# A change to a kernel

A Trainium2 kernel in raw Bass. Each change is traced through the code before it is run; then its result is given, and at the end why.

## The inputs

From the reference program:

~~~python
D_MODEL = 2048
BATCH = 1
SEQ = 512
DEPTH = 2
DEC_BATCH = 1
DEC_SEQ = 32
PAST_LEN = 256
CHUNK = 64
QBLOCK = 128
HEAD_DIM = 128
GROUP_W = D_MODEL // 4
H_FOX = GROUP_W // HEAD_DIM
H_BAND = GROUP_W // HEAD_DIM
H_SWA_Q = GROUP_W // HEAD_DIM
H_SWA_KV = H_SWA_Q // 2
H_MEM = 4
MEM_HD = GROUP_W // H_MEM
N_MEM = 256
BAND_PREV = 8
BAND_CTX = BAND_PREV * CHUNK
SWA_WINDOW = 128
SWA_PREV = SWA_WINDOW // CHUNK
REL_CLIP = 128
ROPE_THETA = 10000.0
LN_EPS = 1e-5
FORGET_BIAS_INIT = 3.0
NEG_INF = -1e30
ALPHA = (2 * DEPTH) ** 0.25
BETA = (8 * DEPTH) ** -0.25
FOX_W = H_FOX * HEAD_DIM
BAND_W = H_BAND * HEAD_DIM
SWA_Q_W = H_SWA_Q * HEAD_DIM
SWA_KV_W = H_SWA_KV * HEAD_DIM
MEM_W = H_MEM * MEM_HD
IN_SIZES = (FOX_W, FOX_W, FOX_W, H_FOX, BAND_W, BAND_W, BAND_W, SWA_Q_W, SWA_KV_W, SWA_KV_W, MEM_W, D_MODEL)
IN_TOTAL = sum(IN_SIZES)
kernel_name = 'hybrid_streaming_encoder_step'
~~~

The reference program's inputs, by name, type and shape:

~~~text
x_prompt: float32 [1, 512, 2048]
x_sample: float32 [1, 32, 2048]
cache_fox_k: float32 [2, 1, 256, 4, 128]
cache_fox_v: float32 [2, 1, 256, 4, 128]
cache_fox_logf: float32 [2, 1, 256, 4]
cache_band_k: float32 [2, 1, 256, 4, 128]
cache_band_v: float32 [2, 1, 256, 4, 128]
cache_swa_k: float32 [2, 1, 128, 2, 128]
cache_swa_v: float32 [2, 1, 128, 2, 128]
cache_mem_k: float32 [2, 1, 256, 4, 128]
cache_mem_v: float32 [2, 1, 256, 4, 128]
mem_prompt: float32 [1, 256, 2048]
ln_in_g: float32 [2048]
ln_in_b: float32 [2048]
w_in: float32 [2, 2048, 6660]
b_f: float32 [2, 4]
rel_bias: float32 [2, 4, 257]
sinks: float32 [2, 4]
w_mem_kv: float32 [2, 2048, 1024]
w_out: float32 [2, 2048, 2048]
ln_g: float32 [2, 2048]
ln_b: float32 [2, 2048]
~~~

## The kernel

This version passes the check below. Parts that the changes do not touch are left out, as marked.

~~~python
from contextlib import ExitStack
from itertools import count
import concourse.bass as bass
from concourse import mybir
ALU = mybir.AluOpType
ACT = mybir.ActivationFunctionType
F32 = mybir.dt.float32
F32R = mybir.dt.float32r
AX_X = mybir.AxisListType.X
P = 128
DM = 2048
KC = DM // P
SEQ, DEC, PAST = 512, 32, 256
TOK = SEQ + DEC
HALF = TOK // 2
DEPTH = 2
NMEM = 256
# ... lines 18 to 21 left out
EPS = 1e-5
SCALE = HD ** -0.5
NEG = -1e30
RELW = SEQ + P
TILES = [(i * P, P) for i in range(SEQ // P)] + [(SEQ, DEC)]
NT = len(TILES)
MEM_TILES = 2 * GH
HEAD_TILES = 4
PLAIN_TILES = 2
# ... lines 31 to 34 left out
O_ROWS = P_ROWS + PAIR_TILES * PAIRS
WT = O_ROWS + KC
FIRST_TILES = MEM_TILES + PLAIN_TILES
# ... lines 38 to 40 left out
LT = O0 + 2 * KC
KS = KC // 2
UPPER, LOWER = slice(0, KS), slice(KS, KC)
# ... lines 44 to 54 left out
Q_SPLITS = 3 * GH
class Group:
    def __init__(self, blocks, cached, own, place, sink=False):
        self.blocks, self.cached, self.own, self.place, self.sink = blocks, cached, own, place, sink
        self.width = [P * len(b) for b in blocks] + [P * cached + own]
        self.at = [sum(w + 1 for w in self.width[:i]) for i in range(NT)]
        self.order = [i for _, _, i in place]
CAUSAL = [list(range(i + 1)) for i in range(4)]
FOX = Group(CAUSAL, 2, DEC, [(1, 0, 2), (1, 384, 0), (2, 0, 1), (0, 0, 3), (3, 0, 4)])
BAND = Group(CAUSAL, 2, DEC, [(1, 0, 2), (1, 384, 0), (2, 0, 1), (0, 0, 3), (3, 0, 4)])
SWA = Group([[0], [0, 1], [1, 2], [2, 3]], 1, DEC, [(0, 0, 1), (0, 256, 2), (1, 0, 3), (1, 256, 0), (2, 0, 4)], sink=True)
MEM = Group([[0, 1]] * 4, 2, 0, [(0, 0, 0), (0, 256, 1), (1, 0, 2), (1, 256, 3), (2, 0, 4)])
SW = sum(w + 1 for w in FOX.width)
PTW = 10 * P + 3 * DEC
PE_PLAN = [
    [("mem", 0), ("mem", 1), ("mem", 2), ("mem", 3), ("mem", 4), ("mem", 5), ("mv", 4), ("mem", 6), ("mv", 5),
# ... lines 71 to 90 stand in the diff
     ("w", 6), ("mv", 6), ("w", 7), ("mv", 7), ("tokens", 0)]]
NG = 8
GC = KC // NG
NQ = 4
LAST_POOL = 3
# ... lines 96 to 127 left out
class Chain:
# ... lines 129 to 137 left out
    def link(self, ins):
        self.step(ins)
        self.wait()
def encoder_step(nc, wt, wff, bff, x_t, mem_t, fox_k, fox_v, fox_logf, band_k, band_v, swa_k, swa_v, mem_k, mem_v,
                 rel_pad, sinks, ln_gt, ln_bt, ident_d, causal_d, swa_mask_d, cos_d, sin_d,
                 y_o, fk_o, fv_o, fl_o, bk_o, bv_o, sk_o, sv_o, mk_o, mv_o):
    with ExitStack() as ctx:
        top = [nc.sbuf_base]
        top[0] += -top[0] % 64
        def sb_at(name, shape, off, dt=F32):
            return nc.alloc_sbuf_tensor_at(name, shape, dt, offset=off)
        def sb(name, shape, dt=F32):
# ... lines 150 to 152 left out
            off = top[0]
            top[0] += size + -size % 64
            return sb_at(name, shape, off, dt)
        def sem(name):
            return ctx.enter_context(nc.semaphore(name))
# ... lines 158 to 170 stand in the diff
        LNB = sb("LNB", [P, 5, TOK])
        ones = sb("ones", [P, P])
        arena = top[0]
        MTH = sb("MTH", [P, KC, NMEM], F32R)
        MTR = sb_at("MTR", [P, KC, NMEM], top[0])
        MTL = sb("MTL", [P, KC, NMEM], F32R)
        arena_end, top[0] = top[0], arena
        KT = sb("KT", [P, TOK])
        CU = sb("CU", [P, HALF])
        CS = sb("CS", [P, HALF])
        QT = sb("QT", [P, TOK])
        VT = sb("VT", [P, TOK])
# ... lines 183 to 186 left out
        S = sb("S", [P, SW])
# ... lines 188 to 191 left out
        BD = sb("BD", [P, TOK])
        OS = sb_at("OS", [P, TOK], top[0])
        cos = sb("cos", [P, TOK])
        assert top[0] <= arena_end, (top[0], arena_end)
        top[0] = arena_end
# ... lines 197 to 199 left out
        CL = sb_at("CL", [GH, PAST], top[0] + 16 * NMEM)
        top[0] += 16 * NMEM + 4 * PAST
        ident = sb("ident", [P, P])
        causal = sb("causal", [P, P])
        swam = sb("swam", [P, 2 * P])
        snk = sb("snk", [P, DEPTH * GH])
        gT = sb("gT", [P, (DEPTH + 1) * KC])
        bT = sb("bT", [P, (DEPTH + 1) * KC])
        bF = sb("bF", [GH, DEPTH])
        WFR = sb("WFR", [P, DEPTH * KC, GH])
# ... lines 210 to 214 left out
        XST = sb("XST", [P, 6, NT])
# ... lines 216 to 220 left out
        RSTD, NMR, VE, SCR = LNB[:, 0, :], LNB[:, 1, :], LNB[:, 3, :], LNB[:, 4, :]
# ... lines 222 to 229 left out
        s_const = sem("s_const")
        s_toep = sem("s_toep")
        s_turn = sem("s_turn")
        s_x = [sem(f"s_x{i}") for i in range(NT)]
        raw = [sem("raw0"), sem("raw1")]
# ... lines 235 to 245 left out
        o_x = sem("o_x")
# ... lines 247 to 250 left out
        lo = sem("lo")
# ... lines 252 to 259 left out
        x_turn = sem("x_turn")
        x_smp = sem("x_smp")
# ... lines 262 to 275 left out
        vr = sem("vr")
# ... lines 277 to 280 left out
        nx = sem("nx")
        to = sem("to")
        tf = sem("tf")
        xh = sem("xh")
# ... lines 285 to 301 left out
        ve = sem("ve")
# ... lines 303 to 354 left out
        def z2(slot):
            return GB[:, 2 * slot:2 * slot + 2, 0:HALF]
        def split2(t):
            return t.rearrange("p (h c) -> p h c", h=2)
        def half(h):
# ... lines 360 to 366 stand in the diff
        WHB, WLB = (t.rearrange("p s k m -> p (s k) m") for t in (WH[:, :, :, :], WL[:, :, :, :]))
        BACK = OY[:, UPPER, half(1)]
        def slot(p, name):
            return (len(BLOCKS) * (p % SW_PAIRS) + BLOCKS.index(name)) % SLOTS
        def weight_block(p, name):
            at = slice(KS * slot(p, name), KS * (slot(p, name) + 1))
            return WHB[:, at, :], WLB[:, at, :]
        def weight_source(name):
            s, rows = {"a11": (0, UPPER), "s1": (0, UPPER), "a12": (0, LOWER), "s4": (0, LOWER), "a21": (1, UPPER),
                       "s3": (1, UPPER), "s2": (1, UPPER), "a22": (1, LOWER)}[name]
            return WR[:, s, rows, :]
        def x_piece(name):
            rows, h = {"t3": (UPPER, 1), "t2": (UPPER, 0), "t1": (LOWER, 1), "t4": (LOWER, 0)}[name]
            hi_part = {"t3": TX[:, 0, :, :], "t2": TX[:, 1, :, :], "t1": XH[:, UPPER, half(1)],
                       "t4": XL[:, UPPER, half(1)]}[name]
            return OY[:, rows, half(h)], hi_part, TLOW[:, rows, half(h)]
        def gate_part(at):
            lead = at % GATE_STEP
            cols = WFF[:, at - lead:at - lead + GATE_STEP * KC].rearrange("p (k s) -> p k s", s=GATE_STEP)
# ... lines 386 to 391 stand in the diff
            held, = own(eng, count)
            eng.wait_ge(s_one, 1)
            eng.wait_ge(sem, held)
        @block.sync
        def _(sp):
            sp.dma_start(WR[:, 0, :, :], wt[0]).then_inc(raw[0], 16)
            for p in range(NQ):
                cs = slice(p * KC // NQ, (p + 1) * KC // NQ)
                sp.dma_start(MTR[:, cs, :], mem_t[:, cs, :]).then_inc(ld_mem[p], 16)
            def load_rows(i):
                t0, r = TILES[i]
                sp.dma_start(token_rows(i), x_t[t0:t0 + r, :]).then_inc(s_x[i], 16)
# ... lines 404 to 425 stand in the diff
                    for s in range(2):
                        sp.wait_ge(lo, m * 2 + (tile + s - 1))
                        sp.dma_start(WR[:, s, :, :], wt[m * 2 + (row + s)]).then_inc(raw[s], 16)
            def load_pair(l, i):
                p, row = l * SW_PAIRS + i, l * WT + H_ROWS + 2 * (i + 1)
                def load(s, rows, done):
                    sp.dma_start(WR[:, s, rows, :], wt[row + s][:, rows, :]).then_inc(done[s], 16)
                if i == 0:
                    sp.wait_ge(lo, l * LT + FIRST_TILES - 1)
                    load(0, UPPER, raw_u)
                    sp.wait_ge(lo, l * LT + FIRST_TILES)
                    load(1, UPPER, raw_u)
                    load(1, LOWER, raw_l)
                    load(0, LOWER, raw_l)
                    return
                sp.wait_ge(b_lo, made(p - 1, "s1"))
                load(0, UPPER, raw_u)
                sp.wait_ge(w_sum, summed_up(p - 1, "s4"))
                load(1, UPPER, raw_u)
                sp.wait_ge(b_lo, made(p - 1, "s4"))
                load(0, LOWER, raw_l)
# ... lines 447 to 453 stand in the diff
                    sp.wait_ge(b_lo, made((l + 1) * SW_PAIRS - 1, name))
                    sp.dma_start(WR[:, s, :, :], wt[l * WT + LAST_ROWS + s]).then_inc(raw[s], 16)
                for h in range(2):
                    load_weights(0, KC // 2, l * LT + O0 + h * KC, l * WT + O_ROWS)
            for g in LAST_STORES:
                cs = slice(g * GC, (g + 1) * GC)
                if g < NG - LAST_POOL:
                    sp.wait_ge(nx, KC * rounds(DEPTH, 1) + (g + 1) * GC)
                else:
                    sp.wait_ge(last_x, (g - NG + LAST_POOL + 1) * GC)
                sp.dma_start(y_o[cs, :, half(1)].rearrange("c p t -> p c t"), OY[:, cs, half(1)]).then_inc(o_x, 16)
            sp.wait_ge(o_x, 16 * NG * (2 * DEPTH + 1))
        @block.tensor
        def _(pe):
            def gemm_half(n, s, hf, free, hooks={}):
# ... lines 469 to 471 left out
                for i, (w, x) in enumerate(((WH, XH), (WL, XH), (WH, XL))):
                    if hf == 0 and i == 1:
                        pe.wait_ge(lo, n + 1)
# ... lines 475 to 483 left out
            def first_out_tiles(n, m, l, middle, between, mean):
# ... lines 485 to 498 left out
                for s in range(2):
                    pe.wait_ge(hi, n + s + 1)
                    pe.wait_ge(zf[s], m)
                    for i, (w, x) in passes:
                        if i == 1:
                            pe.wait_ge(lo, n + s + 1)
# ... lines 505 to 513 left out
            def out_tile(n, s, hf, free, split=None, middle=None):
# ... lines 515 to 517 left out
                for at, (i, k) in enumerate(order):
                    w, x = ((WH, XH), (WL, XH), (WH, XL))[i]
                    if at == KC - 1:
                        pe.wait_ge(lo, n + 1)
# ... lines 522 to 685 left out
            def late_head(l, j):
                u, kl, vu = l * HEADS + 2 * GH + 4 * j, l * K_LOADS + 2 * GH + 3 * j, l * V_UNITS + 2 * GH + j
                dm, q = l * GH + 2 * j, 4 * j
                def own_probs():
                    turn_probs(SWA, u)
                    pe.wait_ge(c_out, taken(late_pair(l, j, 1), "c12"))
# ... lines 692 to 710 left out
                pe.wait_ge(c_out, taken(final, "c12"))
# ... lines 712 to 742 left out
            def forget(l, hs, middle):
                pe.wait_ge(ffl, l + 1)
                rnd = rounds(l, hs[-1] if l else 0)
                pe.wait_ge(xh, KC * (rnd + 1))
                if l == 0:
                    pe.wait_ge(nx, KC)
# ... lines 749 to 755 left out
                for k in range(KC):
                    pe.wait_ge(xl, NG * rnd + k // GC + 1)
# ... lines 758 to 762 left out
            def turn_mem(l, i):
                f = i - GH
                pe.wait_ge(tf, l * GH + max(f, 1))
                pe.wait_ge(zf[i % 2], l * (LT // 2) + i // 2 + 2)
                if f == 0:
                    pe.wait_ge(s_const, 16 * N_CONST)
                for c in range(2):
                    mm = pe.transpose(GB[:, 1 + 2 * (f % 2), P * c:P * (c + 1)],
                                      MT[:, i % 2, P * c:P * (c + 1)], ident[:, :])
                mm.then_inc(to, 1)
            def turn_x(c):
                if c == 0:
                    pe.wait_ge(s_turn, 16 * N_TURN)
                    pe.wait_ge(x_norm, NT)
                    for k in range(KC):
                        mm = pe.transpose(AB[:, 3, DEC * k:DEC * (k + 1)], XTS[0:DEC, P * k:P * (k + 1)],
                                          ident[0:DEC, 0:DEC])
                    mm.then_inc(x_turn, 1)
# ... lines 781 to 787 stand in the diff
                pe.wait_ge(hi, n + 1)
                pe.wait_ge(zf[s], l * (LT // 2) + j // 2 + 1)
                for i, (w, x) in enumerate(((WH, MTH), (WL, MTH), (WH, MTL))):
                    if i == 1:
                        pe.wait_ge(lo, n + 1)
# ... lines 793 to 804 left out
            for l in range(DEPTH):
# ... lines 806 to 817 left out
                for s in range(2):
                    pe.wait_ge(zf[s], l * (LT // 2) + MEM_TILES // 2 + 1)
# ... lines 820 to 844 left out
        def _(act):
            chain = Chain(act, c_al)
            def w_hi(n, s, m):
                act.wait_ge(raw[s], 16 * m)
                act.copy(WH[:, s, :, :], WR[:, s, :, :]).then_inc(hi, 1)
# ... lines 850 to 853 left out
            def exps(g, u, places=range(NT)):
                if g is MEM:
                    act.wait_ge(mk, 5 * u + 5)
                    act.wait_ge(pv, 2 * u + 2)
                    for b, col, i in g.place:
                        r, w = TILES[i][1], g.width[i]
                        act.activation(S[0:r, g.at[i]:g.at[i] + w], AB[0:r, b, col:col + w], ACT.Exp,
                                       bias=nmx[0:r, i:i + 1], accum_out=esum[0:r, i:i + 1]).then_inc(ex, 1)
# ... lines 862 to 869 left out
            def scale_probs(g, u):
                act.wait_ge(inv_sum, u + 1)
                for i in g.order:
                    r, w = TILES[i][1], g.width[i]
                    s = S[0:r, g.at[i]:g.at[i] + w]
                    act.activation(s, s, ACT.Identity, scale=rsum[0:r, i:i + 1]).then_inc(pr, 1)
# ... lines 876 to 956 left out
            def take_head(i, u, l):
                dst = OS if i < GH else BD
# ... lines 959 to 1036 left out
            def late_head(l, j):
# ... lines 1038 to 1074 left out
                act.wait_ge(c_out, taken(c, "c12"))
# ... lines 1076 to 1099 left out
            def last_head(l, u, kl, dm, at, d):
# ... lines 1101 to 1106 left out
                act.copy(XH[:, UPPER, half(1)], BACK).then_inc(back_hi, 1)
# ... lines 1108 to 1135 left out
            def mem_load():
                for p in range(NQ):
                    cs = slice(p * KC // NQ, (p + 1) * KC // NQ)
                    act.dma_start(MTR[:, cs, :], mem_t[:, cs, :]).then_inc(ld_mem[p], 16)
            def mem_hi(r):
                for p in range(NQ):
                    cs = slice(p * KC // NQ, (p + 1) * KC // NQ)
                    act.wait_ge(ld_mem[p], 16 * (r + 1))
                    act.copy(MTH[:, cs, :], MTR[:, cs, :]).then_inc(m_hi, 1)
            def take_shift(rnd, banks, cols):
                act.wait_ge(mu0, rnd + 1)
                act.mul(SHIFT[:, cols], AB[:, banks[0], 0:HALF], KC).then_inc(sh, 1)
            def square(rnd, c, s, cols):
                act.wait_ge(cen, c + (rnd * KC + 1))
                act.wait_ge(sm2, c + (rnd * KC + 1))
                act.activation(SQ[s][:, cols], OY[:, c, cols], ACT.Square).then_inc(sqr, 1)
            def seed(r, h):
                rnd, cols = sums(r, h), half(h)
# ... lines 1154 to 1160 stand in the diff
                act.wait_ge(n2, NG * sums(r, h) + g + 1)
                act.activation(OY[:, c, cols], OY[:, c, cols], ACT.Identity, bias=bT[:, at:at + 1],
                               scale=gT[:, at:at + 1]).then_inc(nx, 1)
                if split or (c % GC == GC - 1 and not (r == DEPTH and h == 1)):
                    act.wait_ge(nx, rnd * KC + c + 1)
                if split:
                    act.copy(XH[:, c, cols], OY[:, c, cols]).then_inc(xh, 1)
                if c % GC == GC - 1 and not (r == DEPTH and h == 1):
                    cs = slice(g * GC, (g + 1) * GC)
                    act.dma_start(y_o[cs, :, cols].rearrange("c p t -> p c t"), OY[:, cs, cols]).then_inc(o_x, 16)
            def gate_weights(l):
                act.copy(gate_part(0), WFR[:, l * KC:(l + 1) * KC, :]).then_inc(ffh, 1)
            def mem_done(l, j):
# ... lines 1174 to 1181 left out
                act.copy(MT[:, s, :], GB[:, 2 * s, 0:NMEM]).then_inc(zf[s], 1)
                if j < GH:
                    act.wait_ge(zf[s], l * (LT // 2) + j // 2 + 2)
                    act.dma_start(mk_o[l, j], MT[:, s, :]).then_inc(o_mk[s], 16)
            def first_sum(i):
                r = TILES[i][1]
                act.wait_ge(s_x[i], 16)
                act.activation(spent[i][0:r, :], token_rows(i), ACT.Identity,
                               accum_out=XST[0:r, 0, i:i + 1]).then_inc(x_sum, 1)
            def first_square(i):
                r = TILES[i][1]
                act.wait_ge(x_mean, i + 1)
                act.activation(spent[3 + i][0:r, :], token_rows(i), ACT.Square, bias=XST[0:r, 1, i:i + 1],
                               accum_out=XST[0:r, 2, i:i + 1]).then_inc(x_sq, 1)
            def first_seed():
                act.wait_ge(x_ve, 1)
                act.activation(XST[:, 4, :], XST[:, 3, :], ACT.Ln).then_inc(c_ax, 1)
                act.wait_ge(c_ax, 1)
                act.activation(XST[:, 4, :], XST[:, 4, :], ACT.Exp, scale=-0.5).then_inc(x_sd, 1)
# ... lines 1201 to 1212 stand in the diff
            act.preload_act_table_set("natural_log_exp_and_others")
            for l in range(DEPTH):
                for kind, i in ACT_PLAN[l]:
                    if kind == "w1":
                        w_hi(1, 1, 1)
                    elif kind == "sum":
                        first_sum(i)
                    elif kind == "square":
                        first_square(i)
                    elif kind == "sample":
                        act.wait_ge(s_const, 16 * N_CONST)
                        gate_weights(0)
                        first_sample()
                    elif kind == "seed" and l == 0:
                        first_seed()
# ... lines 1228 to 1234 stand in the diff
                    elif kind == "late":
                        for c in range(KC - 3, KC):
                            x_chunk(l, 0, c)
                    else:
                        mem_done(l, i)
# ... lines 1240 to 1242 left out
                chain.link(act.activation(T1, T1, ACT.Exp, scale=-1.0))
                act.preload_act_table_set("natural_log")
                act.activation(T1, T1, ACT.Ln, bias=1.0).then_inc(ffe, 1)
# ... lines 1246 to 1296 left out
            act.copy(NMR[:, half(1)], AB[:, 1, 0:HALF]).then_inc(last_mean, 1)
# ... lines 1298 to 1303 left out
        def _(dve):
            chain = Chain(dve, c_da)
            def w_lo(n, s):
                dve.wait_ge(hi, n + 1)
                dve.tensor_tensor(WL[:, s, :, :], WR[:, s, :, :], WH[:, s, :, :].bitcast(F32),
                                  ALU.subtract).then_inc(lo, 1)
            def soft_in(g, u, l=None, j=None, k=0, places=range(NT)):
# ... lines 1311 to 1316 left out
                for place in places:
# ... lines 1318 to 1321 left out
                    src, dst = AB[0:r, b, col:col + w], S[0:r, at:at + w]
                    def add(c0, c1, bias, ):
                        chain.step(dve.tensor_tensor(dst[:, c0:c1], src[:, c0:c1], bias, ALU.add))
                    if g is MEM:
                        dve.tensor_reduce(nmx[0:r, i:i + 1], src, AX_X, ALU.max, negate=True).then_inc(mk, 1)
# ... lines 1327 to 1377 left out
            def rope(dst, r):
# ... lines 1379 to 1381 left out
                dve.tensor_tensor(dst[:, :], dst[:, :], QT[:, :], ALU.add).then_inc(roped, 1)
            def rope_query(src, r, u):
# ... lines 1384 to 1387 left out
                dve.tensor_tensor(QL, src[:, :], QH.bitcast(F32), ALU.subtract).then_inc(late_q, 1)
# ... lines 1389 to 1392 left out
            def k_lo(kl, w, cached):
                dve.wait_ge(kh, kl + 1)
                dve.tensor_tensor(KL[:, 0:w], KT[:, 0:w], KH[:, 0:w].bitcast(F32), ALU.subtract)
                dve.tensor_tensor(KCL[:, 0:P * cached], KTC[:, 0:P * cached], KCH[:, 0:P * cached].bitcast(F32),
                                  ALU.subtract).then_inc(k_low, 1)
            def q_lo(s, qn):
                dve.wait_ge(qh, qn + 1)
                dve.scalar_tensor_tensor(split2(QL), z2(s), SCALE, split2(QH.bitcast(F32)), ALU.mult, ALU.subtract) \
                    .then_inc(zf[s], 1)
            def weight_sum(p, name):
                if name == "s3":
                    for s in range(2):
                        dve.wait_ge(raw_u[s], 16 * (p + 1))
                    ins = dve.tensor_tensor(weight_source("s3"), weight_source("a11"), weight_source("a21"), ALU.subtract)
                elif name == "s2":
                    dve.wait_ge(raw_l[1], 16 * (p + 1))
                    dve.wait_ge(b_lo, made(p, "s3"))
                    ins = dve.tensor_tensor(weight_source("s2"), weight_source("a22"), weight_source("s3"), ALU.subtract)
                elif name == "s1":
                    dve.wait_ge(b_lo, made(p, "a11"))
                    dve.wait_ge(w_sum, summed_up(p, "s2"))
                    ins = dve.tensor_tensor(weight_source("s1"), weight_source("s2"), weight_source("a11"), ALU.add)
                else:
                    dve.wait_ge(b_lo, made(p, "a12"))
                    dve.wait_ge(w_sum, summed_up(p, "s2"))
                    ins = dve.tensor_tensor(weight_source("s4"), weight_source("a12"), weight_source("s2"), ALU.subtract)
                ins.then_inc(w_sum, 1)
            def block_lo(p, name):
                hi_part, lo_part = weight_block(p, name)
                dve.wait_ge(b_hi, made(p, name))
                dve.tensor_tensor(lo_part, weight_source(name), hi_part.bitcast(F32), ALU.subtract).then_inc(b_lo, 1)
            def take_product(p, name, dst=None):
                product = {"u2": "p6", "c11": "p2", "u3": "p7", "c22": "p5", "u4": "p5", "c12": "p3", "c21": "p4"}[name]
                other = {"u2": CU, "c11": CU, "u3": CS, "u4": CS}.get(name)
                other = dst[:, half(name == "c12")] if other is None else other[:, :]
                out = CS[:, :] if name == "u2" else dst[:, half(name in ("c22", "u4", "c12"))]
                dve.wait_ge(b_pe, ran(p, product))
                if name in ("u2", "c11"):
                    dve.wait_ge(c_copy, p + 1)
                else:
                    dve.wait_ge(c_out, taken(p, {"u3": "u2", "c22": "u3", "u4": "u2", "c12": "u4", "c21": "u3"}[name]))
                dve.tensor_tensor(out, bank(product), other, ALU.add).then_inc(c_out, 1)
            def token_sums(l, names):
                dve.wait_ge(o_x, 16 * NG * (2 * l + 1))
                dve.wait_ge(xl, NG * (2 * l + 1))
                t3, t2, t1, t4 = (x_piece(name)[0] for name in TOKEN_SUMS)
                for name in names:
                    if name == "t3":
                        ins = dve.tensor_tensor(t3, t1, t3, ALU.subtract)
                    elif name == "t2":
                        dve.wait_ge(x_sums, token_sum(l, "t3"))
                        ins = dve.tensor_tensor(t2, t3, t2, ALU.add)
                    elif name == "t1":
                        dve.wait_ge(x_sums, token_sum(l, "t2"))
                        ins = dve.tensor_tensor(t1, t1, t2, ALU.subtract)
                    else:
                        ins = dve.tensor_tensor(t4, t4, t2, ALU.subtract)
                    ins.then_inc(x_sums, 1)
            def x_sum_low(l, name):
# ... lines 1452 to 1454 left out
                dve.tensor_tensor(lo_part, source, hi_part.bitcast(F32), ALU.subtract).then_inc(x_tlo, 1)
            def first_head(l, u, vu, kl):
                b = pairs_of(l, 0)[1]
                weight_sum(b, "s3")
# ... lines 1459 to 1468 stand in the diff
                weight_sum(b, "s4")
                block_lo(b, "s1")
                x_sum_low(l, "t1")
                soft_in(FOX, u, l, 0, places=range(2))
                block_lo(b, "s4")
                soft_in(FOX, u, l, 0, places=range(2, NT))
# ... lines 1475 to 1479 left out
                take_product(b, "c11", VT)
                invert_sums(u)
                weight_sum(b + 1, "s3")
                take_product(b, "c22", GA)
# ... lines 1484 to 1491 stand in the diff
                block_lo(a, "a12")
                weight_sum(a, "s1")
                weight_sum(a, "s4")
                gate_early(u)
# ... lines 1496 to 1502 left out
                take_product(a, "c11", dst)
# ... lines 1504 to 1511 left out
            def head(g, l, i, u, vu, kl):
# ... lines 1513 to 1516 left out
                dve.wait_ge(qh, l * Q_SPLITS + i + 1)
# ... lines 1518 to 1550 left out
            def last_gated(h, l):
                at = half(h)
                dve.wait_ge(oe, 2 * HEADS * (l + 1) + 2)
                dve.scalar_tensor_tensor(OY[:, KC - 1, at], OY[:, KC - 1, at], 0.5, GA[:, at], ALU.mult,
                                         ALU.mult).then_inc(gdl, 1)
# ... lines 1556 to 1559 left out
            def o_lo(c, h, l):
                dve.wait_ge(oh[h], c + (l * KC + 1))
                dve.tensor_tensor(XL[:, c, half(h)], OY[:, c, half(h)], XH[:, c, half(h)].bitcast(F32),
                                  ALU.subtract).then_inc(ol[h], 1)
            def gate_early(u):
                dve.wait_ge(eg, u + 1)
                dve.scalar_tensor_tensor(ES[:, :], ES[:, :], 1.0, GA[:, :], ALU.add, ALU.mult).then_inc(early, 1)
            def gate_late(u, out):
                dve.wait_ge(early, u - u // HEADS * (HEADS - SPILLED) + 1)
                dve.wait_ge(oe, 2 * u + 4)
                dve.scalar_tensor_tensor(out[:, :], out[:, :], 0.5, ES[:, :], ALU.mult, ALU.mult).then_inc(gd, 1)
# ... lines 1571 to 1720 left out
            def mem_lo(r, quarters=range(NQ)):
                for p in quarters:
                    cs = slice(p * KC // NQ, (p + 1) * KC // NQ)
# ... lines 1724 to 1726 left out
            def centre(c, cols):
                dve.tensor_tensor(OY[:, c, cols], OY[:, c, cols], SHIFT[:, cols], ALU.subtract).then_inc(cen, 1)
            def add_up(rnd, c, cols):
                dve.wait_ge(cen, c + (rnd * KC + 1))
                dve.wait_ge(sm1, c + (rnd * KC + 1))
                dve.tensor_tensor(SUM1[:, cols], SUM1[:, cols], OY[:, c, cols], ALU.add).then_inc(sm1, 1)
            def add_squares(rnd, c, s, cols):
                dve.wait_ge(sqr, c + (rnd * KC + 1))
                dve.wait_ge(sm2, c + (rnd * KC + 2))
                dve.tensor_tensor(SUM2[:, cols], SUM2[:, cols], SQ[s][:, cols], ALU.add).then_inc(sm2, 1)
            def rstd(r, h):
                rnd, cols = sums(r, h), half(h)
                mean, mean_sq = AB[:, h, 0:HALF], AB[:, 2 + h, 0:HALF]
                ve, scr, nmr, inv = VE[:, cols], SCR[:, cols], NMR[:, cols], RSTD[:, cols]
                dve.wait_ge(m2, rnd + 1)
                dve.scalar_tensor_tensor(ve, mean_sq, EPS, scr, ALU.add, ALU.subtract).then_inc(vr, 1)
# ... lines 1743 to 1746 left out
                dve.scalar_tensor_tensor(nmr, mean, -1.0, inv, ALU.mult, ALU.mult).then_inc(bs, 1)
            def across(row, cols):
                t = row[:, cols]
                return t.unsqueeze(1).broadcast_to([P, GC, cols.stop - cols.start])
            def normalise(r, h, g):
                rnd, cols, cs = sums(r, h), half(h), slice(g * GC, (g + 1) * GC)
                dve.tensor_tensor(OY[:, cs, cols], OY[:, cs, cols], across(RSTD, cols), ALU.mult).then_inc(n1, 1)
                dve.wait_ge(n1, NG * rnd + g + 1)
                if g == 0:
                    dve.wait_ge(bs, rnd + 1)
                dve.tensor_tensor(OY[:, cs, cols], OY[:, cs, cols], across(NMR, cols), ALU.add).then_inc(n2, 1)
# ... lines 1758 to 1764 stand in the diff
                    y = OY[:, g * GC:(g + 1) * GC, cols]
                    dve.tensor_tensor(y, y, every_chunk(mean), ALU.subtract).then_inc(n1, 1)
                def scaled(g):
                    y = OY[:, g * GC:(g + 1) * GC, cols]
# ... lines 1769 to 1775 stand in the diff
                chain.link(dve.tensor_tensor(scr, scr, inv, ALU.mult))
                dve.scalar_tensor_tensor(across, scr, 1.5, inv, ALU.add, ALU.mult).then_inc(last_inv, 1)
                dve.scalar_tensor_tensor(inv, scr, 1.5, inv, ALU.add, ALU.mult).then_inc(last_inv, 1)
                less_mean(1)
                dve.wait_ge(last_inv, 1)
                for g in range(NG - LAST_POOL):
                    scaled(g)
                    if g + 2 < NG - LAST_POOL:
                        less_mean(g + 2)
            def x_lo(r, h, g):
                rnd, cols, cs = rounds(r, h), half(h) if r else slice(0, SEQ), slice(g * GC, (g + 1) * GC)
                dve.wait_ge(xh, rnd * KC + (g + 1) * GC)
                dve.tensor_tensor(XL[:, cs, cols], OY[:, cs, cols], XH[:, cs, cols].bitcast(F32), ALU.subtract) \
                    .then_inc(xl, 1)
            def gate_weights_low(l):
                dve.wait_ge(ffh, l + 1)
                dve.tensor_tensor(gate_part(GATE_LOW), WFR[:, l * KC:(l + 1) * KC, :], gate_part(0).bitcast(F32),
                                  ALU.subtract).then_inc(ffl, 1)
            def take_turned(l, f):
                dve.wait_ge(to, l * GH + f + 1)
                dve.wait_ge(o_mv[f % 2], 16 * (l * (GH // 2) + f // 2 + 1))
                dve.tensor_copy(MVN[:, f % 2, :], GB[:, 1 + 2 * (f % 2), 0:NMEM]).then_inc(tf, 1)
            def first_sum(i):
                r = TILES[i][1]
                dve.wait_ge(s_x[i], 16)
                dve.tensor_reduce(XST[0:r, 0, i:i + 1], token_rows(i), AX_X, ALU.add).then_inc(x_sum, 1)
# ... lines 1802 to 1806 left out
            def first_rstd():
                ve, inv, t = XST[:, 3, :], XST[:, 4, :], XST[:, 5, :]
                dve.wait_ge(x_sq, NT)
                dve.tensor_scalar(ve, XST[:, 2, :], 1.0 / DM, EPS, ALU.mult, ALU.add).then_inc(x_ve, 1)
                dve.wait_ge(x_sd, 1)
                chain.link(dve.scalar_tensor_tensor(t, inv, -0.5, ve, ALU.mult, ALU.mult))
                chain.link(dve.tensor_tensor(t, t, inv, ALU.mult))
                chain.link(dve.scalar_tensor_tensor(inv, t, 1.5, inv, ALU.add, ALU.mult))
            def first_norm(i):
                r, x = TILES[i][1], token_rows(i)
                dve.tensor_scalar(x, x, XST[0:r, 1, i:i + 1], XST[0:r, 4, i:i + 1], ALU.add, ALU.mult) \
                    .then_inc(x_norm, 1)
            def first_sample():
                def every_token(t):
                    return t[:, 0:KC].unsqueeze(2).broadcast_to([P, KC, DEC])
                dve.wait_ge(x_turn, 1)
                x = OY[:, :, SEQ:TOK]
# ... lines 1824 to 1837 stand in the diff
            for released, count in ((zd, 1), (zf[0], 1), (zf[1], 1), (tf, 1), (gd, 1), (oe, 2), (pv, 2), (sm1, 1),
                                    (sm2, 2)):
                dve.sem_inc(released, count)
            dve.memset(one[:, :], 1.0)
            dve.memset(ones[:, :], 1.0 / DM).then_inc(s_one, 1)
# ... lines 1843 to 1846 left out
            heads_chain = chain
            for l in range(DEPTH):
                chain = chains["ln" if l else "first"]
                for kind, i in DVE_PLAN[l]:
                    if kind == "w1":
                        w_lo(1, 1)
                        first_mean(0)
                    elif kind == "sum":
                        first_sum(i)
                        first_mean(i)
# ... lines 1857 to 1863 stand in the diff
                        rstd(l, 1)
                    elif kind == "norm" and l == 0:
                        first_norm(i)
                    elif kind == "norm":
                        normalise(l, 1, i)
# ... lines 1869 to 1875 stand in the diff
                    elif kind == "w":
                        w_lo(l * LT + i + 2, i % 2)
                    elif kind == "late":
                        for g in range(NG - 3, NG):
# ... lines 1880 to 1882 left out
                chain = chains["ff"]
                dve.wait_ge(ffd, l + 1)
                bf = bF[:, l:l + 1]
                chain.step(dve.tensor_copy(split2(T1), AB[GATE_LOW:GATE_LOW + GH, 0:2, 0:HALF]))
                chain.link(dve.tensor_scalar(split2(LF), AB[0:GH, 0:2, 0:HALF], bf, None, ALU.add))
                chain.link(dve.tensor_tensor(LF, LF, T1, ALU.add))
                dve.scalar_tensor_tensor(T1, LF, -1.0, LF, ALU.mult, ALU.max).then_inc(ffa, 1)
                x_sum_low(l, "t3")
                dve.wait_ge(ffe, l + 1)
                dve.scalar_tensor_tensor(LF, LF, 0.0, T1, ALU.min, ALU.subtract).then_inc(flr, 1)
# ... lines 1893 to 1900 left out
                dve.tensor_tensor_scan(NR[:, SEQ + PAST:], unit.broadcast_to([GH, DEC]), LF[:, SEQ:TOK],
                                       NR[:, SEQ + PAST - 1:SEQ + PAST], ALU.mult, ALU.subtract).then_inc(ncr, 1)
                chain = heads_chain
# ... lines 1904 to 1906 left out
                chain = chains["pair"]
                for j in range(PAIRS):
                    late_head(l, j)
                chain = chains["ln"]
# ... lines 1911 to 1913 left out
                for h in range(2):
                    n, m = l * LT + O0 + h * KC, l * (LT // 2) + (O0 + h * KC) // 2 + 1
                    rnd, cols = sums(r, h), half(h)
                    def residual(c, s):
                        dve.wait_ge(zd, n + c + 2)
                        dve.wait_ge(ld_xr[s], 16 * (l * KC + h * (KC // 2) + c // 2 + 1))
                        dve.scalar_tensor_tensor(OY[:, c, cols], XR[:, s, cols], ALPHA, GB[:, 2 * s + h, 0:HALF],
                                                 ALU.mult, ALU.add).then_inc(zf[s], 1)
# ... lines 1922 to 1933 left out
                    for c in range(KC):
# ... lines 1935 to 1948 left out
                        elif c % GC == 1 and (r < DEPTH or c < KC - 1):
                            normalise(r, 0, c // GC)
                            if r == DEPTH and c == KC - 3:
                                normalise(r, 0, NG - 1)
                        elif c == GC and r < DEPTH:
                            gate_weights_low(r)
                        elif c >= 6 and r < DEPTH:
                            x_lo(r, 0, c // GC - 3)
                    if h == 0:
                        o_lo(KC - 1, 1, l)
            last_normalise()
        @block.gpsimd
# ... lines 1961 to 1966 stand in the diff
                    pool.dma_start(mv_o[l, i - GH], MVN[:, i % 2, :].rearrange("p (b d) -> p b d", b=2)) \
                        .then_inc(o_mv[i % 2], 16)
                pool.wait_ge(flr, l + 1)
                pool.dma_start(fl_o[l], LF).then_inc(o_fl, 16)
# ... lines 1971 to 1979 left out
                for i in range(2 * GH):
# ... lines 1981 to 1989 left out
                    if g is FOX:
                        pool.dma_start(BI[:, :], nc_rows[h].partition_broadcast(P)).then_inc(ld_bias, 16)
# ... lines 1992 to 1997 left out
                    if g is FOX:
# ... lines 1999 to 2002 left out
                        pool.tensor_tensor(BD[0:DEC, SEQ:TOK], BI[0:DEC, SEQ + PAST:], causal[0:DEC, 0:DEC],
                                           ALU.add).then_inc(bdr, 1)
                    else:
                        pool.memset(BI[0:P // 2, SEQ - P // 2:SEQ], NEG).then_inc(bmr, 1)
                    if i:
                        pool.wait_ge(c_out, taken(a, "c12"))
                    else:
                        pool.wait_ge(zf[0], l * (LT // 2) + MEM_TILES // 2 + 2)
                    pool.dma_start(ko[l, h], KT[:, :]).then_inc(o_k, 16)
                    pool.wait_ge(c_out, taken(b, "c12"))
                    pool.dma_start(vo[l, h], VT[:, :]).then_inc(o_v, 16)
                    if u < DEPTH * GH:
                        src = bass.AP(rel_pad.tensor, u * RELW, [[RELW, 1], [0, P], [1, RELW]])
                        pool.dma_start(rel_rows[u:u + 1], src).then_inc(s_toep, 16)
# ... lines 2017 to 2028 left out
                for j in range(PAIRS):
# ... lines 2030 to 2045 left out
                    pool.wait_ge(c_out, taken(late_pair(l, j, 1), "c12"))
                    pool.dma_start(sv_o[l, j], VT[:, TOK - P - DEC:TOK]).then_inc(o_v, 16)
                    spill(2 * GH + 2 * j, u, BD)
                    if j:
                        pool.wait_ge(o_x, 16 * NG * (2 * l + 1))
                        pool.wait_ge(b_pe, ran(d, "p7"))
                        pool.dma_start(BACK, y_o[UPPER, :, half(1)].rearrange("c p t -> p c t")).then_inc(ld_back, 16)
# ... lines 2053 to 2102 left out
def kernel(**inputs):
# ... lines 2104 to 2108 left out
    def cols(w, c, n=P):
# ... lines 2110 to 2142 left out
    inv = (10000.0 ** (-np.arange(half) / half)).astype(f32)
# ... lines 2144 to 2147 left out
    causal = np.where(r[None, :] <= r[:, None], 0.0, NEG)
# ... lines 2149 to 2192 left out
~~~

## The check

Each version is built for the chip and then run in the instruction-level simulator with its race detector on. The run must end, and the outputs must be finite and agree with the reference within bounds. A version can fail by a data race, a semaphore race, a deadlock, NaN or inf, wrong values, a read of memory that it has not written, or a refusal by the build. The simulator fills memory that was never written with NaN and refuses most reads of bytes that still belong to an earlier tile.

## Change 1, to the kernel above

~~~diff
--- before.py
+++ after.py
@@ -71,20 +71,19 @@
      ("mem", 7), ("mv", 6), ("forget", 0)],
     [("mem", 0), ("mem", 1), ("mem", 2), ("forget", 0), ("mem", 3), ("mem", 4), ("mem", 5), ("mv", 4), ("mem", 6),
      ("mv", 5), ("mem", 7), ("mv", 6), ("forget", 1)]]
-TURNED = {5: {2: 0, 4: 1, 7: 2, 9: 3, 12: 4, 14: 5}, 6: {2: 6, 4: 7, 7: 8, 9: 9, 12: 10, 14: 11},
-          7: {1: 12, 3: 13, 5: 14, 7: 15}}
+TURNED = {7: {i: i for i in range(KC)}}
 ACT_PLAN = [
-    [("w1", 0), ("sum", 0), ("square", 0), ("mem", 0), ("square", 1), ("square", 2), ("mem", 1), ("square", 3),
-     ("square", 4), ("seed", 0), ("mem", 2), ("mem", 3), ("mem", 4), ("sample", 0), ("x", 0), ("x", 1), ("x", 2),
-     ("mem", 5), ("x", 3), ("x", 4), ("x", 5), ("mem", 6), ("x", 6), ("x", 7), ("mem", 7)],
+    [("w1", 0), ("sum", 0), ("square", 0), ("mem", 0), ("square", 1), ("mem", 1), ("square", 2), ("mem", 2),
+     ("square", 3), ("square", 4), ("seed", 0), ("mem", 3), ("mem", 4), ("mem", 5), ("x", 0), ("sample", 0), ("x", 1),
+     ("x", 2), ("x", 3), ("mem", 6), ("x", 4), ("x", 5), ("x", 6), ("x", 7), ("mem", 7)],
     [("seed", 0), ("mem", 0), ("late", 0), ("mem", 1), ("x", 0), ("mem", 2), ("x", 1), ("x", 2), ("x", 3), ("mem", 3),
      ("x", 4), ("mem", 4), ("x", 5), ("mem", 5), ("x", 6), ("x", 7), ("mem", 6), ("mem", 7)]]
 DVE_PLAN = [
-    [("w1", 0), ("sum", 1), ("sum", 2), ("w", 0), ("sum", 3), ("sum", 4), ("w", 1), ("rstd", 0), ("norm", 0),
-     ("w", 2), ("norm", 1), ("norm", 2), ("norm", 3), ("norm", 4), ("w", 3), ("sample", 0), ("x", 0), ("x", 1),
-     ("w", 4), ("x", 2), ("mv", 4), ("x", 3), ("w", 5), ("x", 4), ("x", 5), ("mv", 5), ("x", 6), ("x", 7),
-     ("low", 0), ("low", 1), ("low", 2), ("low", 3), ("low", 4), ("mv", 6), ("low", 5), ("low", 6), ("low", 7),
-     ("mv", 7), ("w", 6), ("w", 7), ("tokens", 0)],
+    [("w1", 0), ("sum", 1), ("w", 0), ("sum", 2), ("w", 1), ("sum", 3), ("sum", 4), ("w", 2), ("rstd", 0), ("norm", 0),
+     ("w", 3), ("norm", 1), ("norm", 2), ("w", 4), ("norm", 3), ("norm", 4), ("mv", 4), ("w", 5), ("sample", 0),
+     ("x", 0), ("low", 0), ("x", 1), ("low", 1), ("x", 2), ("low", 2), ("mv", 5), ("x", 3), ("low", 3), ("x", 4),
+     ("x", 5), ("x", 6), ("x", 7), ("low", 4), ("low", 5), ("mv", 6), ("low", 6), ("low", 7), ("w", 6), ("mv", 7),
+     ("w", 7), ("tokens", 0)],
     [("rstd", 0), ("norm", 0), ("w", 0), ("norm", 1), ("late", 0), ("w", 1), ("low", 0), ("norm", 2), ("norm", 3),
      ("w", 2), ("low", 1), ("norm", 4), ("low", 2), ("low", 3), ("w", 3), ("norm", 5), ("low", 4), ("w", 4),
      ("norm", 6), ("norm", 7), ("low", 5), ("w", 5), ("mv", 4), ("low", 6), ("low", 7), ("mv", 5),
@@ -158,13 +157,14 @@
         GB = ctx.enter_context(nc.psum_tensor("GB", [P, 4, 512], F32))
         AB = ctx.enter_context(nc.psum_tensor("AB", [P, 4, 512], F32))
         XH = sb("XH", [P, KC, TOK], F32R)
-        XT = sb_at("XT", [P, NT - 1, DM], top[0])
+        XTB = sb_at("XTB", [P, 2, DM], top[0] + 4 * KS * TOK)
         XL = sb("XL", [P, KC, TOK], F32R)
         TLOW = sb_at("TLOW", [P, KC, TOK], top[0], F32R)
         OY = sb("OY", [P, KC, TOK])
         WR = sb("WR", [P, 2, KC, P])
         WH = sb("WH", [P, 2, KC, P], F32R)
         WL = sb("WL", [P, 2, KC, P], F32R)
+        XTA = sb_at("XTA", [P, 2, DM], top[0])
         TX = sb("TX", [P, 2, KS, HALF], F32R)
         lnb_at = top[0]
         XTS = sb_at("XTS", [P, DM], top[0])
@@ -360,7 +360,7 @@
             return slice(h * HALF, (h + 1) * HALF)
         def token_rows(i):
             r = TILES[i][1]
-            return XT[0:r, i, :] if i < NT - 1 else XTS[0:r, :]
+            return XTS[0:r, :] if i == NT - 1 else (XTA[0:r, i, :] if i < 2 else XTB[0:r, i - 2, :])
         def bank(name):
             at = {"p1": 0, "p7": 2, "p6": 1, "p2": 3, "p5": 0, "p3": 1, "p4": 3}[name]
             return GB[:, at, 0:HALF]
@@ -386,6 +386,7 @@
             return cols[:, :, lead:lead + GH]
         def gate_chunk(k):
             return WFF[:, GATE_STEP * k:GATE_STEP * k + GATE_LOW + GH]
+        LAST_VE = AB[:, 2, 0:HALF]
         def pt_col(j):
             return PT[:, P * j:P * (j + 1)]
         def wait_apart(eng, sem, count):
@@ -404,22 +405,14 @@
             def load_first(n):
                 sp.wait_ge(lo, n - 1)
                 sp.dma_start(WR[:, n % 2, :, :], wt[n]).then_inc(raw[n % 2], 16)
+            sp.dma_start(WR[:, 1, :, :], wt[1]).then_inc(raw[1], 16)
             load_rows(0)
-            sp.dma_start(WR[:, 1, :, :], wt[1]).then_inc(raw[1], 16)
             load_rows(1)
             load_first(2)
             load_rows(2)
+            load_first(3)
             load_rows(3)
             load_rows(4)
-            for dst, src in ((ident, ident_d), (gT, ln_gt), (bT, ln_bt)):
-                sp.dma_start(dst[:, :], src).then_inc(s_turn, 16)
-            load_first(3)
-            for dst, src in ((causal, causal_d), (swam, swa_mask_d)):
-                sp.dma_start(dst[:, :], src).then_inc(s_const, 16)
-            sp.dma_start(snk[:, :], sinks.partition_broadcast(P)).then_inc(s_const, 16)
-            sp.dma_start(bF[:, :], bff).then_inc(s_const, 16)
-            sp.dma_start(WFR[:, :, :], wff).then_inc(s_const, 16)
-            sp.dma_start(CL[:, :], fox_logf[:, 0:PAST]).then_inc(s_const, 16)
             def load_weights(first, last, tile, row):
                 with sp.Fori(first, last) as m:
                     nc.cur_bb.disable_value_cache()
@@ -447,7 +440,15 @@
                 sp.wait_ge(b_lo, made(p - 1, "a22"))
                 load(1, LOWER, raw_l)
             for l in range(DEPTH):
-                load_weights(2 if l == 0 else 0, FIRST_TILES // 2, l * LT, l * WT)
+                if l == 0:
+                    load_weights(2, FIRST_TILES // 2, 0, 0)
+                    sp.wait_ge(x_smp, 1)
+                    for g in range(NG):
+                        cs = slice(g * GC, (g + 1) * GC)
+                        sp.wait_ge(nx, (g + 1) * GC)
+                        sp.dma_start(y_o[cs].rearrange("c p t -> p c t"), OY[:, cs, :]).then_inc(o_x, 16)
+                else:
+                    load_weights(0, FIRST_TILES // 2, l * LT, l * WT)
                 for i in range(SW_PAIRS):
                     load_pair(l, i)
                 for s, name in ((0, "s4"), (1, "a22")):
@@ -781,7 +782,7 @@
                 if c >= 3:
                     pe.wait_ge(nx, c - 2)
                 for i in range(NT - 1):
-                    mm = pe.transpose(AB[:, c % 3, P * i:P * (i + 1)], XT[:, i, P * c:P * (c + 1)], ident[:, :])
+                    mm = pe.transpose(AB[:, c % 3, P * i:P * (i + 1)], token_rows(i)[:, P * c:P * (c + 1)], ident[:, :])
                 mm.then_inc(x_turn, 1)
             def mem_tile(l, j, turned, middle=None):
                 s, n = j % 2, l * LT + j
@@ -1154,7 +1155,8 @@
                 act.wait_ge(st, rnd + 1)
                 act.activation(SCR[:, cols], AB[:, h, 0:HALF], ACT.Square).then_inc(m2, 1)
                 act.wait_ge(vr, rnd + 1)
-                chain.link(act.activation(SCR[:, cols], VE[:, cols], ACT.Ln))
+                ve = LAST_VE if r == DEPTH and h == 1 else VE[:, cols]
+                chain.link(act.activation(SCR[:, cols], ve, ACT.Ln))
                 act.activation(RSTD[:, cols], SCR[:, cols], ACT.Exp, scale=-0.5).then_inc(sd, 1)
             def x_chunk(r, h, c, split=True):
                 rnd, cols, at, g = rounds(r, h), half(h), r * KC + c, c // GC
@@ -1201,12 +1203,11 @@
             def first_sample():
                 act.wait_ge(x_smp, 1)
                 act.copy(XH[:, :, SEQ:TOK], OY[:, :, SEQ:TOK]).then_inc(x_smph, 1)
-            def first_hi(g):
+            def first_affine(g):
                 for c in range(g * GC, (g + 1) * GC):
-                    act.wait_ge(nx, c + 1)
-                    act.copy(XH[:, c, 0:SEQ], OY[:, c, 0:SEQ]).then_inc(xh, 1)
-                cs = slice(g * GC, (g + 1) * GC)
-                act.dma_start(y_o[cs].rearrange("c p t -> p c t"), OY[:, cs, :]).then_inc(o_x, 16)
+                    act.wait_ge(x_turn, c + 2)
+                    act.activation(OY[:, c, 0:SEQ], AB[:, c % 3, :], ACT.Identity, bias=bT[:, c:c + 1],
+                                   scale=gT[:, c:c + 1]).then_inc(nx, 1)
             w_hi(0, 0, 1)
             mem_hi(0)
             act.wait_ge(s_one, 1)
@@ -1228,7 +1229,7 @@
                     elif kind == "seed":
                         seed(l, 1)
                     elif kind == "x" and l == 0:
-                        first_hi(i)
+                        first_affine(i)
                     elif kind == "x":
                         for c in range(i * GC, (i + 1) * GC):
                             x_chunk(l, 1, c)
@@ -1459,10 +1460,10 @@
                 block_lo(b, "a11")
                 block_lo(b, "s3")
                 token_sums(l, ["t1", "t4"])
+                k_lo(kl, TOK, FOX.cached)
+                q_lo(1, l * Q_SPLITS)
                 weight_sum(b, "s2")
                 x_sum_low(l, "t2")
-                k_lo(kl, TOK, FOX.cached)
-                q_lo(1, l * Q_SPLITS)
                 block_lo(b, "s2")
                 block_lo(b, "a12")
                 weight_sum(b, "s1")
@@ -1484,8 +1485,8 @@
                 take_product(b, "u4", VT)
                 block_lo(b + 1, "a11")
                 block_lo(b + 1, "s3")
+                take_product(b, "c12", VT)
                 weight_sum(b + 1, "s2")
-                take_product(b, "c12", VT)
                 block_lo(b + 1, "s2")
                 take_product(b, "c21", GA)
             def after_head(i, l, u, a, dst, done):
@@ -1758,7 +1759,7 @@
             def last_normalise():
                 rnd, cols = sums(DEPTH, 1), half(1)
                 mean, mean_sq, across = AB[:, 1, 0:HALF], AB[:, 3, 0:HALF], AB[:, 0, 0:HALF]
-                ve, scr, inv = VE[:, cols], SCR[:, cols], RSTD[:, cols]
+                ve, square, scr, inv = LAST_VE, SCR[:, cols], GB[:, 0, 0:HALF], RSTD[:, cols]
                 def every_chunk(t):
                     return t.unsqueeze(1).broadcast_to([P, GC, HALF])
                 def less_mean(g):
@@ -1769,7 +1770,7 @@
                     dve.wait_ge(n1, NG * rnd + g + 1)
                     dve.tensor_tensor(y, y, every_chunk(across), ALU.mult).then_inc(n2, 1)
                 dve.wait_ge(m2, rnd + 1)
-                dve.scalar_tensor_tensor(ve, mean_sq, EPS, scr, ALU.add, ALU.subtract).then_inc(vr, 1)
+                dve.scalar_tensor_tensor(ve, mean_sq, EPS, square, ALU.add, ALU.subtract).then_inc(vr, 1)
                 less_mean(0)
                 dve.wait_ge(sd, rnd + 1)
                 chain.link(dve.scalar_tensor_tensor(scr, inv, -0.5, ve, ALU.mult, ALU.mult))
@@ -1824,14 +1825,14 @@
                 chain.link(dve.tensor_tensor(x, AB[:, 3, :].rearrange("p (c t) -> p c t", c=KC), every_token(gT),
                                              ALU.mult))
                 dve.tensor_tensor(x, x, every_token(bT), ALU.add).then_inc(x_smp, 1)
-            def first_affine(g):
+            def first_hi(g):
                 for c in range(g * GC, (g + 1) * GC):
-                    dve.wait_ge(x_turn, c + 2)
-                    dve.tensor_scalar(OY[:, c, 0:SEQ], AB[:, c % 3, :], gT[:, c:c + 1], bT[:, c:c + 1], ALU.mult,
-                                      ALU.add).then_inc(nx, 1)
-            def first_sample_low():
+                    dve.wait_ge(nx, c + 1)
+                    dve.tensor_copy(XH[:, c, 0:SEQ], OY[:, c, 0:SEQ]).then_inc(xh, 1)
+            def first_sample_low(rows):
                 dve.wait_ge(x_smph, 1)
-                dve.tensor_tensor(XL[:, :, SEQ:TOK], OY[:, :, SEQ:TOK], XH[:, :, SEQ:TOK].bitcast(F32), ALU.subtract)
+                dve.tensor_tensor(XL[:, rows, SEQ:TOK], OY[:, rows, SEQ:TOK], XH[:, rows, SEQ:TOK].bitcast(F32),
+                                  ALU.subtract)
             dve.memset(XST[:, :, :], 1.0)
             dve.memset(WFF[:, :].bitcast(F32), 0.0)
             dve.memset(esum[:, :], 1.0)
@@ -1857,7 +1858,7 @@
                     elif kind == "sample":
                         first_sample()
                     elif kind == "x":
-                        first_affine(i)
+                        first_hi(i)
                     elif kind == "rstd" and l == 0:
                         first_rstd()
                     elif kind == "rstd":
@@ -1869,7 +1870,9 @@
                     elif kind == "low":
                         if l == 0 and i == 0:
                             gate_weights_low(0)
-                            first_sample_low()
+                            first_sample_low(UPPER)
+                        if l == 0 and i == NG // 2:
+                            first_sample_low(LOWER)
                         x_lo(l, 1 if l else 0, i)
                     elif kind == "tokens":
                         token_sums(l, ["t3", "t2"])
@@ -1961,6 +1964,14 @@
         def _(pool):
             for i, done in enumerate((o_k, o_v, o_mv[0], o_mv[1])):
                 pool.dma_start(rsum[i:i + 1, NT:NT + 1], ident_d[0:1, 0:1]).then_inc(done, 16)
+            pool.wait_ge(lo, 4)
+            for dst, src in ((ident, ident_d), (gT, ln_gt), (bT, ln_bt)):
+                pool.dma_start(dst[:, :], src).then_inc(s_turn, 16)
+            pool.wait_ge(lo, 5)
+            for dst, src in ((WFR[:, :, :], wff), (bF[:, :], bff), (CL[:, :], fox_logf[:, 0:PAST]),
+                             (causal[:, :], causal_d), (swam[:, :], swa_mask_d),
+                             (snk[:, :], sinks.partition_broadcast(P))):
+                pool.dma_start(dst, src).then_inc(s_const, 16)
             for l in range(DEPTH):
                 for i in range(GH, 2 * GH):
                     pool.wait_ge(tf, l * GH + i - GH + 2)
~~~

### Trace

1. Hunks in order.
 - Plans: TURNED puts all sixteen `turn_x` in memory tile 7. ACT_PLAN and DVE_PLAN are reordered.
 - Buffers: XT splits into XTA (at TX) and XTB (inside XL).
 - `token_rows` follows the split, and LAST_VE is AB bank 2.
 - SP: `raw[1]` load goes first, `load_first(3)` moves earlier, and the constant loads leave. The first y_o store arrives, waiting on `x_smp` and `nx`.
 - PE: `turn_x` reads `token_rows`.
 - ACT: the last seed reads LAST_VE. `first_affine` moves to ACT and `first_hi` to DVE.
 - DVE: `k_lo`/`q_lo` precede `weight_sum s2`, `c12` precedes the next `s2`, the last normalise uses GB bank 0, and the sample low is split.
 - Pool: nine constant loads behind `lo` 4 and `lo` 5, on `s_turn` and `s_const`.

2. Space. XL is 16*544*4 = 34816 bytes. XTB starts at 4*8*544 = 17408 and takes 2*2048*4 = 16384, ending at 33792, inside XL's LOWER rows. XTA takes 16384 at TX, which is 2*8*272*4 = 17408. Both fit and no total grows.

3. Does an XL write reach XTB while PE still reads it? `low` 0 to 3 and `first_sample_low(UPPER)` write chunks 0 to 7, below byte 17408. `low` 4 and the LOWER sample come after DVE's `("x", 7)`, whose last wait is `nx` >= 16. ACT gives `nx` 16 after `act.wait_ge(x_turn, c + 2)` with c = 15, so x_turn = 17 and every transpose is done. TX is written from the later token sums. The placement of `spent` is left out.

4. Do the startup plans cycle? DVE: `w1` gives lo 2 and x_mean 1; sum 1; `w 0` needs hi 3 from ACT's mem 0; sum 2; `w 1` needs hi 4 (mem 1); sums 3 and 4; `w 2` needs hi 5 (mem 2). This takes each `mem_done` to convert the weights two tiles ahead, which the omitted lines must contain.
 ACT: square 1 needs x_mean 2, given before `w 0`. Square 2 needs 3, given before `w 1`. Squares 3 and 4 follow mem 2. Seed needs x_ve after x_sq 5, and DVE reaches rstd after `w 2`. `w 3` pairs with mem 3 and `w 4` with mem 4. No cycle appears.

5. SP in the same span: `load_first(2)` needs lo 1 and `load_first(3)` lo 2. The loop m = 2..4 needs lo 3 to 8, and lo 8 is `w 5`. `w 5` needs hi 8 from ACT's mem 5, before any x chunk. The stores after it wait on x_smp 1 and nx 2, 4, ..., 16, which ACT produces without SP. o_x still totals 128 for `token_sums`.

6. Inside tile 7: x_turn 1 is the sample in AB bank 3; chunks go to banks 0 to 2. `turn_x(3)` reuses bank 0 after nx 1, and chunk 15 waits nx 13. ACT x 0 needs x_turn 3; its sample needs x_smp, which DVE gives after x_turn 1; ACT then continues. DVE `low 0` needs ffh and x_smph, both from that ACT sample, with DVE's x 0 needing only nx 2. ACT's mem 6 uses a product that PE finished before tile 7. DVE reads bank 3 while ACT reads banks 0 to 2, so no bank collision shows.

7. The moved loads: `s_turn` carries ident, gT and bT, and `s_const` the other six. Counts stay 48 and 96. Who waits for which? gT and bT are read after x_turn, and `turn_x(0)` waits `s_turn`, so those reads are covered. WFR is covered by ACT's `s_const` wait.

8. Who waits before reading ident? PE order is mem 0 to 5, `("mv", 4)`, mem 6, `("mv", 5)`, mem 7. `turn_mem(0, 4)` has f = 0: it waits tf 1, zf[0] 4 and `pe.wait_ge(s_const, 16 * N_CONST)`, then runs `pe.transpose(..., ident[:, :])`. It has no wait on `s_turn`.
 Before the change TURNED[5] held `2: 0`, so `turn_x(0)` waited `s_turn` inside tile 5, ahead of mv 4. Now `turn_x(0)` sits in tile 7, after both mv 4 and mv 5. The guard left with the move.

9. Does anything else order the ident load before mv 4? Among printed lines, PE's waits up to there are hi, lo, zf, tf and s_const. Among printed lines, ACT and DVE do not wait `s_turn`. Pool issues ident after lo 4, then waits only `lo` 5, not ident's completion, then issues the s_const loads.
 Issue order alone gives nothing: the Trainium skill's DMA page says the ordering an author has is the completion semaphore, and the same queue is no substitute. Yet that page also says a semaphore increment is a strongly ordered write, landing after that SDMA engine's earlier writes, and that a software-generated DMA posts from all 16 engines. By that, s_const at 96 would physically imply ident has landed. So the values are likely right; the ordering on ident's own semaphore is absent. Whether the detector grants that transitive order is not stated.

10. Tail: `last_normalise` reads one PSUM input per instruction. AB[3] pairs with SCR in SBUF; inv in SBUF pairs with AB[2]; GB[0] pairs with inv. Writes are fp32. AB[2] held half 0's mean square, consumed by DVE's earlier `rstd`. GB[0] is half 0's slot, consumed by `residual`; half 1 uses banks 1 and 3. ACT reads AB[2] after `vr`, while DVE's `less_mean(0)` reads AB[1].

11. First-head reorder: `k_lo` waits kh and `q_lo` waits qh before `weight_sum(b, "s2")`. A cycle would need ACT to convert s2 before making kh or qh, and that ACT sequence is left out. The same holds for `c12` ahead of the next `s2`. No failure is established.

12. Weighing: the plans, aliases and PSUM reuse trace clean. The one fault on the printed lines is PE reading ident in `turn_mem(0, 4)` with only `s_const` behind it, while the ident DMA signals `s_turn`. It is on every schedule, because `turn_x(0)` is now later in PE's program. The forecast is a data race on ident, tempered by the strongly ordered increments on the Pool queue, which could let the detector accept it.

Verdict before the run: it fails with a data race (chance of passing: 40 in 100).

### Result

The version passed the check.

## Why change 1 passed

A near version deadlocked:

~~~text
DeadlockException: Deadlock detected!
simulate(): machine quiescent with 61 timeline(s) still parked — deadlock:
  core 0 I-1242: parked on SemWait { wait: SyncWait { sync_type: semaphore, id: 163, ant_name: Some("nx"), wait_mode: sem_ge_imm, wait_value: Some(9), wait_reg: None }, receive_overhead_ns: 29 }
~~~

From that version to this one:

~~~diff
--- before.py
+++ after.py
@@ -442,5 +442,5 @@
             for l in range(DEPTH):
                 if l == 0:
-                    load_weights(2, FIRST_TILES // 2 - 1, 0, 0)
+                    load_weights(2, FIRST_TILES // 2, 0, 0)
                     sp.wait_ge(x_smp, 1)
                     for g in range(NG):
@@ -448,5 +448,6 @@
                         sp.wait_ge(nx, (g + 1) * GC)
                         sp.dma_start(y_o[cs].rearrange("c p t -> p c t"), OY[:, cs, :]).then_inc(o_x, 16)
-                load_weights(0 if l else FIRST_TILES // 2 - 1, FIRST_TILES // 2, l * LT, l * WT)
+                else:
+                    load_weights(0, FIRST_TILES // 2, l * LT, l * WT)
                 for i in range(SW_PAIRS):
                     load_pair(l, i)
@@ -1460,8 +1461,8 @@
                 block_lo(b, "s3")
                 token_sums(l, ["t1", "t4"])
+                k_lo(kl, TOK, FOX.cached)
+                q_lo(1, l * Q_SPLITS)
                 weight_sum(b, "s2")
                 x_sum_low(l, "t2")
-                k_lo(kl, TOK, FOX.cached)
-                q_lo(1, l * Q_SPLITS)
                 block_lo(b, "s2")
                 block_lo(b, "a12")
@@ -1485,6 +1486,6 @@
                 block_lo(b + 1, "a11")
                 block_lo(b + 1, "s3")
+                take_product(b, "c12", VT)
                 weight_sum(b + 1, "s2")
-                take_product(b, "c12", VT)
                 block_lo(b + 1, "s2")
                 take_product(b, "c21", GA)
~~~

The place most easily broken is SP's new in-order run of weight loads and y_o stores. FIRST_TILES is 8 + 2 = 10, so `load_weights(2, FIRST_TILES // 2, 0, 0)` loads tiles 4 to 9 before the stores. Its waits are lo 3 to 8; lo 8 is DVE's `("w", 5)`, which precedes `("x", 0)`, so the loads do not depend on `nx`.

The near version stopped at `FIRST_TILES // 2 - 1` and loaded tiles 8 and 9 only after stores that wait up to nx 16. ACT's order is `("x", 3), ("mem", 6), ("x", 4)`. By the pairing with DVE's `("w", 6)`, mem 6 converts tile 8, and `w_hi` waits on `raw[0]`. Chunks x 0 to 3 give nx 8; ACT then waits for SP, and SP waits for nx 10. The message shows a wait for nx 9. The engine is not named: likely `first_hi` at c = 8 or `turn_x(11)`.

The rule comes from the code: an engine's program is in order, so a load placed behind a wait cannot feed work which that wait needs.

Ident holds too: the DMA page says a SWDGE DMA posts from all 16 engines and that each post lands after that engine's earlier writes, so six full s_const posts follow ident's data.

On a chip. No chip run of this version is shown, and a pass in the simulator leaves that open.

The trace in hindsight. The facts of steps 8 and 9 hold; step 12 went wrong in the weight it gave them. It forecast a race on ident because `turn_mem` has only `pe.wait_ge(s_const, 16 * N_CONST)`. Step 9 itself set out why the wait suffices: Pool issues ident first, all six s_const loads follow on Pool, each posts from all 16 SDMA engines, and each post is strongly ordered after that engine's earlier writes. The page's warning concerns a DMA that reads earlier bytes without a completion wait; here PE waits for the full count of the six later loads. Step 12 still ranked it first, and "on every schedule" overstated it. That the detector follows this same chain is likely; the pass alone shows only that it raised nothing.

Step 5 closed the true risk with correct numbers: lo 3 to 8, with lo 8 before any x chunk. Its clause that ACT produces x_smp and nx "without SP" is false: DVE's `first_sample` gives x_smp, and ACT's chunks from x 4 on stand behind mem 6, which needs SP's load of tile 8, here already issued. Step 6 looked at ACT's mem 6 only for its product and left out tile 8's raw weights, the edge that makes step 5's order necessary. `w_hi` and `("w", 6)` point to it; the lines of `mem_done` that would call `w_hi` are left out. Steps 2, 3, 7 and 10 recount correctly.

To carry over. When stores that wait on another engine's progress join a load queue, check that every load that engine needs to reach that progress is issued ahead of them. When a wait on one Pool DMA semaphore replaces another, count whether full later posts from all 16 engines already cover the earlier data.
